# Hand-off of the attention output accumulator in PSUM bank 6 across the tensor, scalar and vector engines, second block's attention phase

A Trainium2 kernel in raw Bass, reviewed for correctness before it was run.

## The reference

~~~python
import jax, jax.numpy as jnp
from jax import lax
import numpy as np
D_MODEL = 1024
BATCH = 1
SEQ = 1024
DEPTH = 1
CHUNK = 64
Q_BLOCK = 128
SB_HEADS = 8
SB_HEAD_DIM = 64
SB_WIDTH = SB_HEADS * SB_HEAD_DIM
RW_HEADS = 8
RW_HEAD_DIM = 64
RW_WIDTH = RW_HEADS * RW_HEAD_DIM
W_LORA = 64
A_LORA = 64
G_LORA = 128
GN_EPS = RW_HEAD_DIM * 1e-5
N_BRANCH = 2
SB_COLS = 3 * SB_WIDTH
RW_COLS = 3 * RW_WIDTH + W_LORA + A_LORA + G_LORA
GATE_COLS = N_BRANCH * D_MODEL
IN_COLS = SB_COLS + RW_COLS + GATE_COLS
D_FF = ((8 * D_MODEL + 3 * 256 - 1) // (3 * 256)) * 256
RMS_EPS = 1e-6
def rms_norm(x, g):
    xf = x.astype(jnp.float32)
    y = xf * lax.rsqrt(jnp.mean(xf * xf, axis=-1, keepdims=True) + RMS_EPS)
    return (y * g).astype(x.dtype)
def token_shift(p):
    return jnp.pad(p, ((0, 0), (1, 0), (0, 0)))[:, :-1]
def stick_breaking_attention(q, k, v):
    B, S, H, Dh = q.shape
    scale = Dh ** -0.5
    outs = []
    for i in range(S // Q_BLOCK):
        q0 = i * Q_BLOCK
        kv_len = q0 + Q_BLOCK
        qb = q[:, q0:kv_len]
        kb = k[:, :kv_len]
        vb = v[:, :kv_len]
        z = jnp.einsum('bqhd,bkhd->bhqk', qb, kb).astype(jnp.float32) * scale
        t_idx = q0 + jnp.arange(Q_BLOCK)[:, None]
        s_idx = jnp.arange(kv_len)[None, :]
        strict = s_idx < t_idx
        log_fail = jnp.where(strict, jax.nn.log_sigmoid(-z), 0.0)
        after = lax.cumsum(log_fail, axis=3, reverse=True) - log_fail
        w = jnp.where(strict, jnp.exp(jax.nn.log_sigmoid(z) + after), 0.0)
        outs.append(jnp.einsum('bhqk,bkhd->bqhd', w.astype(vb.dtype), vb))
    return jnp.concatenate(outs, axis=1)
def wkv7_scan(r, decay, k, v, kk, a):
    B, S, H, N = r.shape
    def to_chunks(t):
        return t.astype(jnp.float32).transpose(1, 0, 2, 3).reshape(S // CHUNK, CHUNK, B, H, N)
    def step(state, inp):
        r_t, w_t, k_t, v_t, kk_t, a_t = inp
        sa = jnp.einsum('bhvk,bhk->bhv', state, -kk_t)
        state = (state * w_t[:, :, None, :]
                 + sa[..., None] * (kk_t * a_t)[:, :, None, :]
                 + v_t[..., None] * k_t[:, :, None, :])
        return state, jnp.einsum('bhvk,bhk->bhv', state, r_t)
    def chunk_step(state, chunk_inp):
        return lax.scan(step, state, chunk_inp)
    state0 = jnp.zeros((B, H, N, N), jnp.float32)
    _, y = lax.scan(chunk_step, state0, tuple(to_chunks(t) for t in (r, decay, k, v, kk, a)))
    return y.reshape(S, B, H, N).transpose(1, 0, 2, 3)
def rwkv7_time_mix(p, mu, w0, w_up, a0, a_up, g_up, k_k, k_a, r_k, lnx_w, lnx_b):
    B, S, _ = p.shape
    H, N = RW_HEADS, RW_HEAD_DIM
    p = p + (token_shift(p) - p) * mu
    o1, o2, o3 = RW_WIDTH, 2 * RW_WIDTH, 3 * RW_WIDTH
    r, k, v = p[..., :o1], p[..., o1:o2], p[..., o2:o3]
    xw = p[..., o3:o3 + W_LORA]
    xa = p[..., o3 + W_LORA:o3 + W_LORA + A_LORA]
    xg = p[..., o3 + W_LORA + A_LORA:]
    w_raw = (w0 + jnp.tanh(xw) @ w_up).astype(jnp.float32)
    decay = jnp.exp(-jnp.exp(-jax.nn.softplus(-w_raw) - 0.5))
    a = jax.nn.sigmoid((a0 + xa @ a_up).astype(jnp.float32))
    g = jax.nn.sigmoid(xg) @ g_up
    kk = (k * k_k).astype(jnp.float32).reshape(B, S, H, N)
    kk = kk / jnp.maximum(jnp.linalg.norm(kk, axis=-1, keepdims=True), 1e-12)
    k = k.astype(jnp.float32) * (1.0 + (a - 1.0) * k_a)
    heads = lambda t: t.astype(jnp.float32).reshape(B, S, H, N)
    r_h, k_h, v_h = heads(r), heads(k), heads(v)
    y = wkv7_scan(r_h, heads(decay), k_h, v_h, kk, heads(a))
    mean = jnp.mean(y, axis=-1, keepdims=True)
    var = jnp.mean(jnp.square(y - mean), axis=-1, keepdims=True)
    y = ((y - mean) * lax.rsqrt(var + GN_EPS)).reshape(B, S, RW_WIDTH) * lnx_w + lnx_b
    bonus = (jnp.sum(r_h * k_h * r_k, axis=-1, keepdims=True) * v_h).reshape(B, S, RW_WIDTH)
    return ((y + bonus) * g).astype(p.dtype)
def first_inputs(seed: int = 0) -> dict:
    key = jax.random.key(seed)
    ks = jax.random.split(key, 24)
    L, D = DEPTH, D_MODEL
    nrm = lambda k_, shape, s: jax.random.normal(k_, shape, jnp.float32) * s
    return {
        "x": nrm(ks[0], (BATCH, SEQ, D), 1.0),
        "norm_mix_pre": 1.0 + nrm(ks[1], (L, D), 0.1),
        "w_in": nrm(ks[2], (L, D, IN_COLS), D ** -0.5),
        "b_gate": nrm(ks[3], (L, GATE_COLS), 0.1),
        "mu_rw": jax.random.uniform(ks[4], (L, RW_COLS), jnp.float32),
        "w0": jax.random.uniform(ks[5], (L, RW_WIDTH), jnp.float32, -6.0, 0.0),
        "w_up": nrm(ks[6], (L, W_LORA, RW_WIDTH), 0.1),
        "a0": nrm(ks[7], (L, RW_WIDTH), 0.1),
        "a_up": nrm(ks[8], (L, A_LORA, RW_WIDTH), 0.5 * A_LORA ** -0.5),
        "g_up": nrm(ks[9], (L, G_LORA, RW_WIDTH), G_LORA ** -0.5),
        "k_k": 0.85 + nrm(ks[10], (L, RW_WIDTH), 0.05),
        "k_a": 1.0 + nrm(ks[11], (L, RW_WIDTH), 0.05),
        "r_k": nrm(ks[12], (L, RW_HEADS, RW_HEAD_DIM), 0.1),
        "lnx_w": 1.0 + nrm(ks[13], (L, RW_WIDTH), 0.1),
        "lnx_b": nrm(ks[14], (L, RW_WIDTH), 0.02),
        "w_sb_out": nrm(ks[15], (L, SB_WIDTH, D), SB_WIDTH ** -0.5),
        "w_rw_out": nrm(ks[16], (L, RW_WIDTH, D), RW_WIDTH ** -0.5),
        "w_o": nrm(ks[17], (L, D, D), D ** -0.5),
        "norm_mix_post": 1.0 + nrm(ks[18], (L, D), 0.1),
        "norm_ffn_pre": 1.0 + nrm(ks[19], (L, D), 0.1),
        "w_ffn_gate": nrm(ks[20], (L, D, D_FF), D ** -0.5),
        "w_ffn_up": nrm(ks[21], (L, D, D_FF), D ** -0.5),
        "w_ffn_down": nrm(ks[22], (L, D_FF, D), D_FF ** -0.5),
        "norm_ffn_post": 1.0 + nrm(ks[23], (L, D), 0.1),
    }
def first_block(x, norm_mix_pre, w_in, b_gate, mu_rw, w0, w_up, a0, a_up, g_up, k_k, k_a, r_k,
              lnx_w, lnx_b, w_sb_out, w_rw_out, w_o, norm_mix_post, norm_ffn_pre,
              w_ffn_gate, w_ffn_up, w_ffn_down, norm_ffn_post):
    B, S, D = x.shape
    for l in range(DEPTH):
        h = rms_norm(x, norm_mix_pre[l])
        proj = h @ w_in[l]
        p_sb = proj[..., :SB_COLS]
        p_rw = proj[..., SB_COLS:SB_COLS + RW_COLS]
        gates = jax.nn.sigmoid(proj[..., SB_COLS + RW_COLS:] + b_gate[l])
        q = p_sb[..., :SB_WIDTH].reshape(B, S, SB_HEADS, SB_HEAD_DIM)
        k = p_sb[..., SB_WIDTH:2 * SB_WIDTH].reshape(B, S, SB_HEADS, SB_HEAD_DIM)
        v = p_sb[..., 2 * SB_WIDTH:].reshape(B, S, SB_HEADS, SB_HEAD_DIM)
        o_sb = stick_breaking_attention(q, k, v).reshape(B, S, SB_WIDTH)
        o_rw = rwkv7_time_mix(p_rw, mu_rw[l], w0[l], w_up[l], a0[l], a_up[l], g_up[l],
                              k_k[l], k_a[l], r_k[l], lnx_w[l], lnx_b[l])
        merged = (gates[..., :D] * (o_sb @ w_sb_out[l])
                  + gates[..., D:] * (o_rw @ w_rw_out[l]))
        x = x + rms_norm(merged @ w_o[l], norm_mix_post[l])
        h = rms_norm(x, norm_ffn_pre[l])
        f = (jax.nn.silu(h @ w_ffn_gate[l]) * (h @ w_ffn_up[l])) @ w_ffn_down[l]
        x = x + rms_norm(f, norm_ffn_post[l])
    return x
MIX_WIDTH = D_MODEL
ATT_WIDTH = MIX_WIDTH // 2
GMLP_WIDTH = MIX_WIDTH - ATT_WIDTH
ATT_HEAD_DIM = 64
N_ATT_HEADS = ATT_WIDTH // ATT_HEAD_DIM
N_GMLP_GROUPS = 8
GMLP_GROUP_DIM = GMLP_WIDTH // N_GMLP_GROUPS
CHUNK_2 = 128
D_FF_2 = 2816
CONV_WIDTH = 3
EPS = 1e-6
Q_END = ATT_WIDTH
K_END = 2 * ATT_WIDTH
V_END = 3 * ATT_WIDTH
U_END = V_END + GMLP_WIDTH
G_END = U_END + GMLP_WIDTH
IN_COLS_2 = G_END + N_ATT_HEADS
def rmsnorm(x, gain):
    xf = x.astype(jnp.float32)
    y = xf * lax.rsqrt(jnp.mean(xf * xf, axis=-1, keepdims=True) + EPS)
    return y.astype(x.dtype) * gain
def forgetting_attention(q, k, v, log_f):
    B, S, H, Dh = q.shape
    nb = S // Q_BLOCK
    c = jnp.cumsum(log_f, axis=1)
    c_k = c.transpose(0, 2, 1)[:, :, None, :]
    key_pos = jnp.arange(S)
    qb = q.reshape(B, nb, Q_BLOCK, H, Dh).transpose(1, 0, 2, 3, 4)
    cb = c.reshape(B, nb, Q_BLOCK, H).transpose(1, 0, 3, 2)
    pb = key_pos.reshape(nb, Q_BLOCK)
    scale = Dh ** -0.5
    def block(args):
        qi, ci, pi = args
        logits = jnp.einsum('bqhd,bkhd->bhqk', qi, k).astype(jnp.float32) * scale
        logits = logits + ci[..., None] - c_k
        causal = pi[:, None] >= key_pos[None, :]
        logits = jnp.where(causal, logits, -jnp.inf)
        p = jax.nn.softmax(logits, axis=-1).astype(v.dtype)
        return jnp.einsum('bhqk,bkhd->bqhd', p, v)
    out = lax.map(block, (qb, cb, pb))
    return out.transpose(1, 0, 2, 3, 4).reshape(B, S, H * Dh)
def chunked_spatial_gating(u, vg, v_gain, w_s, b_s):
    B, S, G, Dg = u.shape
    nc = S // CHUNK_2
    vg = rmsnorm(vg, v_gain.reshape(G, Dg))
    vc = vg.reshape(B, nc, CHUNK_2, G, Dg)
    w = w_s * jnp.tril(jnp.ones((CHUNK_2, CHUNK_2), dtype=w_s.dtype))
    mixed = jnp.einsum('gij,bnjgd->bnigd', w, vc) + b_s.T[None, None, :, :, None]
    return (u * mixed.reshape(B, S, G, Dg)).reshape(B, S, G * Dg)
def conv_ffn(x, w_up, conv_w, conv_b, w_down):
    h = x @ w_up
    h = lax.conv_general_dilated(
        h, conv_w[:, None, :], window_strides=(1,),
        padding=[(CONV_WIDTH - 1, 0)],
        dimension_numbers=('NWC', 'WIO', 'NWC'),
        feature_group_count=h.shape[-1]) + conv_b
    a, g = jnp.split(h, 2, axis=-1)
    return (jax.nn.silu(g) * a) @ w_down
def second_inputs(seed: int = 0) -> dict:
    key = jax.random.key(seed)
    ks = jax.random.split(key, 16)
    f32 = jnp.float32
    x = jax.random.normal(ks[0], (BATCH, SEQ, D_MODEL), f32)
    norm_mix_g = 1.0 + 0.02 * jax.random.normal(ks[1], (DEPTH, D_MODEL), f32)
    w_in = jax.random.normal(ks[2], (DEPTH, D_MODEL, IN_COLS_2), f32) * D_MODEL ** -0.5
    b_forget = 2.0 + 0.5 * jax.random.normal(ks[3], (DEPTH, N_ATT_HEADS), f32)
    gmlp_norm_g = 1.0 + 0.02 * jax.random.normal(ks[4], (DEPTH, GMLP_WIDTH), f32)
    w_spatial = jax.random.normal(ks[5], (DEPTH, N_GMLP_GROUPS, CHUNK_2, CHUNK_2), f32) * CHUNK_2 ** -0.5
    b_spatial = 1.0 + 0.1 * jax.random.normal(ks[6], (DEPTH, N_GMLP_GROUPS, CHUNK_2), f32)
    w_out = jax.random.normal(ks[7], (DEPTH, MIX_WIDTH, D_MODEL), f32) * MIX_WIDTH ** -0.5
    norm_ffn_g = 1.0 + 0.02 * jax.random.normal(ks[8], (DEPTH, D_MODEL), f32)
    w_up = jax.random.normal(ks[9], (DEPTH, D_MODEL, 2 * D_FF_2), f32) * D_MODEL ** -0.5
    conv_w = jax.random.normal(ks[10], (DEPTH, CONV_WIDTH, 2 * D_FF_2), f32) * CONV_WIDTH ** -0.5
    conv_b = 0.01 * jax.random.normal(ks[11], (DEPTH, 2 * D_FF_2), f32)
    w_down = jax.random.normal(ks[12], (DEPTH, D_FF_2, D_MODEL), f32) * D_FF_2 ** -0.5
    norm_final_g = 1.0 + 0.02 * jax.random.normal(ks[13], (D_MODEL,), f32)
    return {"x": x, "norm_mix_g": norm_mix_g, "w_in": w_in, "b_forget": b_forget,
            "gmlp_norm_g": gmlp_norm_g, "w_spatial": w_spatial, "b_spatial": b_spatial,
            "w_out": w_out, "norm_ffn_g": norm_ffn_g, "w_up": w_up, "conv_w": conv_w,
            "conv_b": conv_b, "w_down": w_down, "norm_final_g": norm_final_g}
def second_block(x, norm_mix_g, w_in, b_forget, gmlp_norm_g, w_spatial, b_spatial,
              w_out, norm_ffn_g, w_up, conv_w, conv_b, w_down, norm_final_g):
    B, S, _ = x.shape
    h = x
    for layer in range(DEPTH):
        xn = rmsnorm(h, norm_mix_g[layer])
        proj = xn @ w_in[layer]
        q = proj[..., :Q_END].reshape(B, S, N_ATT_HEADS, ATT_HEAD_DIM)
        k = proj[..., Q_END:K_END].reshape(B, S, N_ATT_HEADS, ATT_HEAD_DIM)
        v = proj[..., K_END:V_END].reshape(B, S, N_ATT_HEADS, ATT_HEAD_DIM)
        log_f = jax.nn.log_sigmoid(
            (proj[..., G_END:] + b_forget[layer]).astype(jnp.float32))
        att = forgetting_attention(q, k, v, log_f)
        uv = jax.nn.gelu(proj[..., V_END:G_END])
        u = uv[..., :GMLP_WIDTH].reshape(B, S, N_GMLP_GROUPS, GMLP_GROUP_DIM)
        vg = uv[..., GMLP_WIDTH:].reshape(B, S, N_GMLP_GROUPS, GMLP_GROUP_DIM)
        sg = chunked_spatial_gating(u, vg, gmlp_norm_g[layer], w_spatial[layer], b_spatial[layer])
        mix = jnp.concatenate([att, sg], axis=-1)
        h = h + mix @ w_out[layer]
        h = h + conv_ffn(rmsnorm(h, norm_ffn_g[layer]), w_up[layer], conv_w[layer],
                         conv_b[layer], w_down[layer])
    return rmsnorm(h, norm_final_g)
def setup_inputs(seed=0):
    out = dict(first_inputs(seed))
    for name, value in second_inputs(seed + 1).items():
        if name != "x":
            out[name + "_2"] = value
    return out
def reference(
    x, norm_mix_pre, w_in, b_gate, mu_rw, w0, w_up, a0, a_up, g_up, k_k, k_a, r_k, lnx_w, lnx_b,
    w_sb_out, w_rw_out, w_o, norm_mix_post, norm_ffn_pre, w_ffn_gate, w_ffn_up, w_ffn_down,
    norm_ffn_post, norm_mix_g_2, w_in_2, b_forget_2, gmlp_norm_g_2, w_spatial_2, b_spatial_2,
    w_out_2, norm_ffn_g_2, w_up_2, conv_w_2, conv_b_2, w_down_2, norm_final_g_2,
):
    x = first_block(
        x, norm_mix_pre, w_in, b_gate, mu_rw, w0, w_up, a0, a_up, g_up, k_k, k_a, r_k, lnx_w,
        lnx_b, w_sb_out, w_rw_out, w_o, norm_mix_post, norm_ffn_pre, w_ffn_gate, w_ffn_up,
        w_ffn_down, norm_ffn_post,
    )
    return second_block(
        x, norm_mix_g_2, w_in_2, b_forget_2, gmlp_norm_g_2, w_spatial_2, b_spatial_2, w_out_2,
        norm_ffn_g_2, w_up_2, conv_w_2, conv_b_2, w_down_2, norm_final_g_2,
    )
_drawn_inputs = setup_inputs
def setup_inputs(seed=0):
    import zlib
    import numpy as np
    out = dict(_drawn_inputs(seed))
    spreads = {}
    factors = {'lnx_b': 5.214,
     'norm_mix_g_2': 5.91,
     'gmlp_norm_g_2': 8.0,
     'norm_ffn_g_2': 5.913,
     'conv_b_2': 28.655,
     'norm_final_g_2': 7.723}
    for name, (base, spread) in spreads.items():
        noise = np.random.default_rng([zlib.crc32(name.encode()), seed]).standard_normal(out[name].shape)
        drawn = base * np.exp(spread * noise) if base else spread * noise
        out[name] = __import__('jax').numpy.asarray(drawn.astype(out[name].dtype))
    for name, factor in factors.items():
        out[name] = (out[name] * factor).astype(out[name].dtype)
    return out
~~~

## The kernel before

This version failed with a data race:

~~~text
PsumBankConflict: PSUM bank conflict (core 0): PE WRITE(PS) and the earlier DVE READ(PS) both use PSUM bank 6, partitions 0-31, and nothing orders them: the earlier instruction is DVE instruction #1304 and engine PE is only synchronized with DVE instructions through #1303. Two engines may not access one 2048-byte PSUM bank within the same 32-partition quadrant at the same time, reads included and whether or not their bytes overlap (here partitions 0-63 on DVE and 0-127 on PE): the bank is one single-ported RAM per partition and the hardware does not arbitrate. On trn2 the NEFF runs to completion and NRT reports TRAINIUM_NC_ERROR_TYPE_PSUM_COLLISION (NRT_EXEC_COMPLETED_WITH_ERR, code 1004), a colliding read can return corrupted data and a colliding Activation or DVE write is mostly dropped; measured for every pairing of a PE write, an Activation read or write and a DVE read or write in one block, clean across quadrants and across banks. Order the two with a semaphore wait, or put them on different banks. (neuron-cc's scheduler fences such pairs, in a pass concourse does not run; Tile serializes the accesses to each PSUM bank.)
Prior Instruction I-7231 : DVE TensorTensor wait:S[att_o_upper]>=65 out=[dt.float32@o_sum_f0_set:[[256, 64], [1, 256]]] in=[dt.float32@PS_set+3072:[[4096, 64], [1, 256]], dt.float32@o_upper_f0_set:[[256, 64], [1, 256]]] op=AluOpType.add  update:S[att_o_summed]++1
[cut]
~~~

Parts that the change does not touch are left out, as marked.

~~~python
from contextlib import ExitStack
import concourse.bass as bass
import numpy as np
from concourse import mybir
F32 = mybir.dt.float32
F32R = mybir.dt.float32r
BF16 = mybir.dt.bfloat16
ALU = mybir.AluOpType
ACT = mybir.ActivationFunctionType
AX_X = mybir.AxisListType.X
P = 128
S = 1024
D = 1024
KT = D // P
NB = S // P
HALF = 512
HD = 64
NPAIR = 4
CH = 64
NCH = S // CH
SB_W = 512
RW_COL0 = 3 * SB_W
GATE_COL0 = RW_COL0 + 3 * SB_W + 256
DFF = 2816
FT = DFF // P
NG = FT // 2
RMS_EPS = 1e-6
GN_EPS = HD * 1e-5
KK_FLOOR = 1e-12
DECAY = float(np.exp(-0.5))
NU = 2 + 6 * NPAIR + 2 * KT
PV = 10
C_PAIR = 0
C_MU2 = C_PAIR + NPAIR * PV
C_GPRE = C_MU2 + 2
C_BGATE = C_GPRE + KT
C_FPRE = C_BGATE + 2 * KT
C_GPRE2 = C_FPRE + KT
C_FPRE2 = C_GPRE2 + KT
C_VG = C_FPRE2 + KT
N_VEC = C_VG + 4
C_CONV = N_VEC
N_COL = C_CONV + FT * 8
def build(nc, a, out):
    ctx = ExitStack()
    with ctx:
        sem_of = {}
        def sem(name):
            if name not in sem_of:
                sem_of[name] = ctx.enter_context(nc.semaphore(name))
            return sem_of[name]
        def sb(name, shape, dt=F32, scope=ctx):
            return scope.enter_context(nc.sbuf_tensor(name, shape, dt))
# ... lines 54 to 60 left out
        o_scr = nc.dram_tensor("o_scratch", [8, P, S], F32, kind="Internal").ap()
        u_scr = nc.dram_tensor("u_scratch", [NU + KT, P, S + 1], F32, kind="Internal").ap()
        x1_scr = nc.dram_tensor("x1_scratch", [P, NB, D], F32, kind="Internal").ap()
        x3_scr = nc.dram_tensor("x3_scratch", [P, NB, D], F32, kind="Internal").ap()
        x2_scr = nc.dram_tensor("x2_scratch", [P, NB, D], F32, kind="Internal").ap()
        PS = ctx.enter_context(nc.psum_tensor("PS", [P, 8, HALF], F32))
# ... lines 67 to 76 left out
        with ExitStack() as scope_B:
            T = lambda n, shape=(P, S), dt=F32: sb(n, list(shape), dt, scope_B)
# ... lines 79 to 87 left out
            with ExitStack() as scope:
# ... lines 89 to 91 left out
                HG = [sb("h_gained", [P, KT, P], scope=scope)]
            with ExitStack() as scope_att:
                T = lambda n, shape=(P, S), dt=F32: sb(n, list(shape), dt, scope_att)
# ... lines 95 to 103 left out
                wT = [T(f"weights_turned{i}", (P, 4, 2, P), F32R) for i in range(2)]
                o_up = [T(f"o_upper{i}", (HD, 2 * P)) for i in range(2)]
                o_rows = T("o_att")
            with ExitStack() as scope_rw:
                T = lambda n, shape=(P, S), dt=F32: sb(n, list(shape), dt, scope_rw)
                atrt = T("a_r_dec", (P, NB, 2, P))
                bt, kt_, bv, v_ = T("b_inc"), T("k_inc"), T("bonus_v"), T("v_mixed")
                with ExitStack() as scope_prep:
                    T = lambda n, shape=(P, S), dt=F32: sb(n, list(shape), dt, scope_prep)
# ... lines 113 to 118 left out
                with ExitStack() as scope_late:
                    T = lambda n, shape=(P, S), dt=F32: sb(n, list(shape), dt, scope_late)
                    XD = T("inverse_t", (P, 16, P))
                    nabrb = T("n_ab_rb", (P, 2, 16, P))
                    nakrk = T("n_ak_rk", (P, 20, P))
                    R = T("a_tok_nak_v", (P, 16, P))
                    tokB, tokK, tokV = (T(n, (P, NB, P)) for n in ("b_tok", "k_tok", "v_tok_rw"))
                    with ExitStack() as s1:
                        TD = sb("inverse", [P, 16, P], scope=s1)
# ... lines 128 to 131 left out
                    with ExitStack() as s1:
                        Ut, Zt = (sb(n, [P, NB, P], scope=s1) for n in ("u_tok", "z_tok"))
                        GT = sb("g_turned", [P, 2, NB, P], scope=s1)
# ... lines 135 to 146 left out
        ATT = [(h, r) for r in range(NB) for h in range(2)]
        NA = len(ATT)
        GROUPS = [(s, b0, min(b0 + 4, r + 1)) for s, (h, r) in enumerate(ATT) for b0 in range(0, r + 1, 4)]
        NGR = len(GROUPS)
# ... lines 151 to 153 left out
        SHARED = {}
# ... lines 155 to 178 left out
        with ExitStack() as scope:
            T = lambda n, shape=(P, S), dt=F32: sb(n, list(shape), dt, scope)
# ... lines 181 to 188 left out
        with ExitStack() as scope:
            T = lambda n, shape=(P, S), dt=F32: sb(n, list(shape), dt, scope)
            hnD, HG2 = T("h_normalised", (P, NB, D)), T("h_gained2", (P, KT, P))
            for_D = (None, xD, x1D, hnD, HG2, gBD, junkD[:, :])
        with ExitStack() as scope:
            T = lambda n, shape=(P, S), dt=F32: sb(n, list(shape), dt, scope)
# ... lines 195 to 204 left out
        with ExitStack() as scope:
            T = lambda n, shape=(P, S), dt=F32: sb(n, list(shape), dt, scope)
            with ExitStack() as s1:
                T = lambda n, shape=(P, S), dt=F32: sb(n, list(shape), dt, s1)
# ... lines 209 to 227 left out
            with ExitStack() as s1:
                T = lambda n, shape=(P, S), dt=F32: sb(n, list(shape), dt, s1)
# ... lines 230 to 304 left out
        ROWS = vector_rows()
        N_ROWS = [N_VEC, 4 * FT, 4 * FT]
# ... lines 307 to 393 left out
        Q_COLS = lambda p: [4 * P * i + p * P for i in range(3)]
        R_COLS = lambda p: [RW_COL0 + 4 * P * i + p * P for i in range(3)]
        UNIT_COLS = Q_COLS(0) + [RW_COL0 + 3 * SB_W, RW_COL0 + 3 * SB_W + P] + R_COLS(0)
# ... lines 397 to 405 left out
        N_MASK_STEPS = 24
        QUAD_OF = {"y32": 0, "inv32": 4, "x": 8, "rw": 12, "uz": 16, "g_step": 20, "h_step": 24}
        TAKEN_OF = {"y32": 0, "inv32": 4, "rw": 8, "g_step": 12, "h_step": 16}
        COPIED_OF = {"x": 0, "uz": 4}
        PREP_OF = {"kk": 1, "decay": 2, "rk": 3, "norm": 4, "all": 5, "bonus": 6}
# ... lines 411 to 417 left out
        UC = NU
# ... lines 419 to 422 left out
        NO = NU + KT
        HALVES_SB = 3 * KT // 2
# ... lines 425 to 555 left out
        def pool_B(e):
            for p in range(NPAIR):
# ... lines 558 to 562 left out
                def o_out(r):
                    e.wait_ge(sem("att_o_summed"), at(2 * r + 2, p, NA))
                    e.tensor_tensor(o_rows[:, r * P:(r + 1) * P], o_sum[r % 2][:, 0:P],
                                    o_sum[r % 2][:, P:2 * P], ALU.add).then_inc(sem("o_att_taken"), 1)
# ... lines 567 to 599 left out
        LAST = NPAIR - 1
# ... lines 601 to 613 left out
        def act_B(e):
# ... lines 615 to 630 left out
            for p in range(NPAIR):
# ... lines 632 to 667 left out
                def turned_H(g):
# ... lines 669 to 672 left out
                    e.activation(wT[g % 2][:, 0:b1 - b0, 0, :],
                                 PS[:, 4 + g % 2, 0:(b1 - b0) * P].rearrange("p (b t) -> p b t", t=P), ACT.Copy)\
                        .then_inc(sem("weights_turned_taken"), 1)
                def o_upper(s):
                    e.wait_ge(sem("weights_used"), at(group_end[s], p, NGR))
                    if s >= 2:
                        e.wait_ge(sem("att_o_summed"), at(s - 1, p, NA))
                    e.activation(o_up[s % 2][:, :], PS[HD:P, o_bank(s), 0:2 * P], ACT.Copy)\
                        .then_inc(sem("att_o_upper"), 1)
                kept(0)
                kept(1)
                for s in range(NA):
                    if s:
                        o_upper(s - 1)
                    for g in step_groups(s):
                        turned_H(g)
# ... lines 689 to 691 left out
                    if p and s == 8:
                        load_rw()
                o_upper(NA - 1)
                if p == 0:
                    load_rw()
# ... lines 697 to 798 left out
        def dve_B(e):
# ... lines 800 to 810 left out
            for p in range(NPAIR):
# ... lines 812 to 832 left out
                def turned_L(g):
                    s, b0, b1 = GROUPS[g]
                    e.wait_ge(sem("weights_turned_taken"), at(g + 1, p, NGR))
                    e.tensor_tensor(wT[g % 2][:, 0:b1 - b0, 1, :],
                                    PS[:, 4 + g % 2, 0:(b1 - b0) * P].rearrange("p (b t) -> p b t", t=P),
                                    f32(wT[g % 2][:, 0:b1 - b0, 0, :]), ALU.subtract).then_inc(sem("att_w_L"), 1)
                def o_add(s):
                    h, r = ATT[s]
                    e.wait_ge(sem("att_o_upper"), at(s + 1, p, NA))
                    if r >= 2:
                        e.wait_ge(sem("o_att_taken"), at(r - 1, p, NB))
                    e.tensor_tensor(o_sum[r % 2][h * HD:(h + 1) * HD, :], PS[0:HD, o_bank(s), 0:2 * P], o_up[s % 2][:, :],
                                    ALU.add).then_inc(sem("att_o_summed"), 1)
                scan_left(0)
                for s in range(NA):
                    if s + 1 < NA:
                        scan_left(s + 1)
                    if s:
                        o_add(s - 1)
                    for g in step_groups(s):
                        turned_L(g)
                    fill(att_pieces(p, s))
                o_add(NA - 1)
                if p == LAST:
                    last_wide(f, fill)
# ... lines 858 to 1045 left out
        def pe_B(e):
# ... lines 1047 to 1052 left out
            for p in range(NPAIR):
# ... lines 1054 to 1090 left out
                def use_weights(g):
# ... lines 1092 to 1094 left out
                    if b0 == 0 and s >= 2:
                        e.wait_ge(sem("att_o_summed"), at(s - 1, p, NA))
                    for b in range(b0, b1):
                        mm = e.matmul(PS[:, o_bank(s), 0:2 * P], vHL[:, b, h, :],
# ... lines 1099 to 1114 left out
                if p == 0:
                    e.wait_ge(sem("lx_ready"), 2)
                e.wait_ge(sem("att_o_summed"), at(NA, p, NA))
                e.wait_ge(s_lora, 48 * p + 48)
                wide(2, lora[0:64, 0, :], lx, rows=slice(0, 64)).then_inc(sem("lora_product"), 1)
# ... lines 1120 to 1502 left out
        UD = UC + KT
        UE = UD + 2 * KT
# ... lines 1505 to 1522 left out
        UE_END = UE + 4 * NG
# ... lines 1524 to 1693 left out
        UF = UE_END
        NF = 1 + 5 * NPAIR
        UG = UF + NF
        F_UNITS = [(part, 0) for part in range(3)]
# ... lines 1698 to 1701 left out
        c_scr = nc.dram_tensor("c_scratch", [8 * S], F32, kind="Internal").ap()
        STEPS = [(p, h, r) for p in range(NPAIR) for h in range(2) for r in range(NB)]
        NS = len(STEPS)
        SGROUPS = [(G, b0, min(b0 + 4, r + 1)) for G, (p, h, r) in enumerate(STEPS) for b0 in range(0, r + 1, 4)]
        sgroup_end = [sum(g[0] <= G for g in SGROUPS) for G in range(NS)]
        groups_of = lambda G: [g for g in range(len(SGROUPS)) if SGROUPS[g][0] == G]
        step_width = lambda G: (STEPS[G][2] + 1) * P
        S0, G0 = NPAIR * NA, NPAIR * NGR
        PH = 2 * NPAIR
        gate_phase = lambda p: 2 * p + 2 if p + 1 < NPAIR else 2 * p + 1
        gate_in = {gate_phase(p): p for p in range(NPAIR)}
        pieces_F = lambda G: (4, 4, 6, 4, 6, 4, 4, 0)[G // NB]
        MIX = (0, 1, 2, 4, 5, 6, 3, 7)
# ... lines 1715 to 1773 left out
        def pool_F(e):
# ... lines 1775 to 1801 left out
            def keys(ph):
                if ph >= 2:
                    e.wait_ge(sem("att_rows_done"), S0 + NB * (ph - 1))
                e.dma_start(c_keys[ph % 2][:, :], c_scr[ph * S:(ph + 1) * S].partition_broadcast(P))\
                    .then_inc(sem(f"F_c_keys_loaded{ph % 2}"), 16)
# ... lines 1807 to 1826 left out
                if l == 4 and gate_in.get(ph, LAST) < LAST:
                    spatial_weights(gate_in[ph] + 1)
                if l == 2 and ph - 1 in gate_in:
                    gated_out(gate_in[ph - 1])
                    spatial_bias(gate_in[ph - 1] + 1)
        def act_F(e):
            ffn_memory_free(e, "E")
            f = filler_F()
            fill = lambda n: act_fill(e, f, n)
            split_H(e, UF + 1)
            def queries_keys(ph):
                p, h = ph // 2, ph % 2
                hs = slice(h * HD, (h + 1) * HD)
                e.wait_ge(sem("q_loaded"), 16 * (NPAIR + p + 1))
                if ph >= 2:
                    e.wait_ge(sem("qk_product"), S0 + NB * (ph - 1))
                e.activation(qs_F[h][hs, :], qn_F[hs, :], ACT.Copy, scale=-HD ** -0.5).then_inc(sem("qk_H_written"), 1)
                e.wait_ge(sem("k_loaded"), 64 * (NPAIR + p + 1))
                e.activation(kH_F[h][:, :], kd_F[h][:, :], ACT.Copy).then_inc(sem("qk_H_written"), 1)
            def values(ph):
                h = ph % 2
                e.wait_ge(sem("v_att_turned"), NPAIR + ph + 1)
                if ph >= 2:
                    e.wait_ge(sem("weights_used"), G0 + sgroup_end[NB * (ph - 1) - 1])
                e.activation(vHL_F[:, :, h, 0:HD], PS[:, 7, :].rearrange("p (b d) -> p b d", d=HD), ACT.Copy)\
                    .then_inc(sem("v_att_tok"), 1)
            for i in range(8):
                fill(8)
                if i == 3:
                    e.wait_ge(sem("F_forget_loaded"), 16)
                    e.wait_ge(sem("F_forget_bias_loaded"), 16)
                    ch = Chain(e, sem("F_forget_steps"))
                    ch(e.activation(f_abs, f_raw, ACT.Abs, bias=b_fg[:, 0:1]))
                    ch(e.activation(f_abs, f_abs, ACT.Exp, scale=-1.0))
                    e.activation(f_abs, f_abs, ACT.Ln, bias=1.0).then_inc(sem("F_forget_ln"), 1)
            fill(8)
            fill(8)
            queries_keys(0)
            values(0)
            def exp(G):
                w, c = step_width(G), G % NA
                e.wait_ge(sem("att_rows_done"), S0 + G + 1)
                e.activation(prob[G % 3][:, 0:w], prob[G % 3][:, 0:w], ACT.Exp, scale=-1.0,
                             bias=neg_max[:, c:c + 1], accum_out=den[:, c:c + 1]).then_inc(sem("F_exp"), 1)
            def turned_H(g):
                G, b0, b1 = SGROUPS[g]
                e.wait_ge(sem("weights_turned"), G0 + g + 1)
                if g >= 2:
                    e.wait_ge(sem("weights_used"), G0 + g - 1)
                e.activation(wT_F[g % 2][:, 0:b1 - b0, 0, :],
                             PS[:, 4 + g % 2, 0:(b1 - b0) * P].rearrange("p (b t) -> p b t", t=P), ACT.Copy)\
                    .then_inc(sem("weights_turned_taken"), 1)
            def o_upper(G):
                e.wait_ge(sem("weights_used"), G0 + sgroup_end[G])
                if G >= 2:
                    e.wait_ge(sem("att_o_summed"), S0 + G - 1)
                e.activation(o_up_F[G % 2][:, :], o_part(G)[HD:P, :], ACT.Copy).then_inc(sem("att_o_upper"), 1)
            def gelu(p):
                for i, t in enumerate((vg_F, u_F)):
                    e.wait_ge(sem(f"F_gate_loaded{i}"), 16 * p + 16)
                    e.activation(t[:, :], t[:, :], ACT.Gelu_apprx_tanh).then_inc(sem("F_gate_scalar"), 1)
            def vg_taken(p, half):
                e.wait_ge(sem("F_gate_product"), 5 * p + 2 + half)
                if p and half == 0:
                    e.wait_ge(sem("F_gate_product"), 5 * p)
                e.activation(vg_tok[:, half * HALF:(half + 1) * HALF], PS[:, 7, :], ACT.Copy)\
                    .then_inc(sem("F_gate_scalar"), 1)
            def vg_squares_of(p):
                e.wait_ge(sem("F_gate_scalar"), 6 * p + 4)
                if p:
                    e.wait_ge(sem("F_gated_stored"), 16 * p)
                e.activation(gated[:, :], vg_tok[:, :], ACT.Square).then_inc(sem("F_gate_scalar"), 1)
            def vg_root(p):
                e.wait_ge(sem("F_gate_vector"), 6 * p + 2)
                e.activation(vg_sd[:, :], vg_ss[:, :], ACT.Sqrt, scale=1.0 / HD, bias=eps[:, 0:1])\
                    .then_inc(sem("F_gate_scalar"), 1)
            exp(0)
            exp(1)
            for G in range(NS):
                ph, l = G // NB, G % NB
                for g in groups_of(G):
                    turned_H(g)
                if G:
                    o_upper(G - 1)
                if G + 2 < NS:
                    exp(G + 2)
                fill(pieces_F(G))
                if ph + 1 < PH:
                    if l == 1:
                        queries_keys(ph + 1)
                    if l == 2:
                        values(ph + 1)
                if ph in gate_in:
                    p = gate_in[ph]
                    if l == 2:
                        gelu(p)
                    if l == 3:
                        vg_taken(p, 0)
                    if l == 4:
                        vg_taken(p, 1)
                        vg_squares_of(p)
                    if l == 5:
                        vg_root(p)
                if ph == PH - 1 and 3 <= l <= 5:
                    for j in (2 * l - 6, 2 * l - 5):
                        mix_H(e, j)
                if ph == PH - 1 and l == 0:
                    fill(0)
            o_upper(NS - 1)
            e.wait_ge(sem("o_att_taken"), NPAIR * NB + NS)
            mix_H(e, 6)
            e.wait_ge(sem("F_gate_vector"), 6 * NPAIR)
            mix_H(e, 7)
        mix_src = lambda j: (o_rows_F[LAST % 2][:, :], gated[:, :])[j - 6] if j >= 6 else f32(hL[:, j, :])
        def mix_H(e, j):
            if j < 6:
                e.wait_ge(s_o[(0, 0, 1, 2, 2, 3)[j]], 48)
            e.activation(hH[:, j, :], mix_src(j), ACT.Copy).then_inc(sem("merged_H"), 1)
        def mix_L(e, j):
            e.wait_ge(sem("merged_H"), KT + j + 1)
            e.tensor_tensor(hL[:, j, :], mix_src(j), f32(hH[:, j, :]), ALU.subtract).then_inc(sem("merged_L"), 1)
        o_part = lambda G: PS[:, 6, 2 * P * (G % 2):2 * P * (G % 2 + 1)]
        def dve_F(e):
            ffn_memory_free(e, "E")
            f = filler_F()
            fill = lambda n: dve_fill(e, f, n)
            ch = Chain(e, sem("F_dve_steps"))
            split_L(e, UF + 1)
            ch(e.memset(ones_row, 1.0))
            def queries_keys(ph):
                h = ph % 2
                hs, other = slice(h * HD, (h + 1) * HD), slice((1 - h) * HD, (2 - h) * HD)
                e.wait_ge(sem("qk_H_written"), 4 * NPAIR + 2 * ph + 1)
                e.scalar_tensor_tensor(out=qs_F[h][other, :], in0=qn_F[hs, :], scalar=-HD ** -0.5,
                                       in1=f32(qs_F[h][hs, :]), op0=ALU.mult, op1=ALU.subtract)\
                    .then_inc(sem("qkv_split"), 1)
                e.wait_ge(sem("qk_H_written"), 4 * NPAIR + 2 * ph + 2)
                e.tensor_tensor(kL_F[h][:, :], kd_F[h][:, :], f32(kH_F[h][:, :]), ALU.subtract)\
                    .then_inc(sem("qkv_split"), 1)
            def values(ph):
                h = ph % 2
                e.wait_ge(sem("v_att_tok"), NPAIR + ph + 1)
                e.tensor_tensor(vHL_F[:, :, h, HD:P], PS[:, 7, :].rearrange("p (b d) -> p b d", d=HD),
                                f32(vHL_F[:, :, h, 0:HD]), ALU.subtract).then_inc(sem("qkv_split"), 1)
            for i in range(8):
                fill(8)
                if i == 3:
                    e.wait_ge(sem("F_forget_loaded"), 16)
                    e.wait_ge(sem("F_forget_bias_loaded"), 16)
                    e.wait_ge(sem("F_forget_ln"), 1)
                    ch(e.tensor_scalar(f_raw, f_raw, b_fg[:, 0:1], 0.0, ALU.add, ALU.min))
                    ch(e.tensor_tensor(f_raw, f_raw, f_abs, ALU.subtract))
                    e.tensor_tensor_scan(c_row, ones_row, f_raw, 0.0, ALU.mult, ALU.add).then_inc(sem("F_c_summed"), 1)
            fill(8)
            fill(8)
            queries_keys(0)
            values(0)
            def logits(G):
                ph, w, c = G // NB, step_width(G), G % NA
                if G % NB == 0:
                    e.wait_ge(sem(f"F_c_keys_loaded{ph % 2}"), 16 * (ph // 2 + 1))
                e.wait_ge(sem("qk_product"), S0 + G + 1)
                if G >= 3:
                    e.wait_ge(sem("weights_turned"), G0 + sgroup_end[G - 3])
                e.tensor_tensor_reduce(prob[G % 3][:, 0:w], bank2(2)[:, 0:w], c_keys[ph % 2][:, 0:w], 1.0, 3e38,
                                       ALU.add, ALU.min, neg_max[:, c:c + 1]).then_inc(sem("att_rows_done"), 1)
            def invert(G):
                c = G % NA
                e.wait_ge(sem("F_exp"), G + 1)
                e.reciprocal(inv_den[:, c:c + 1], den[:, c:c + 1]).then_inc(sem("F_den_inverse"), 1)
            def turned_L(g):
                G, b0, b1 = SGROUPS[g]
                e.wait_ge(sem("weights_turned_taken"), G0 + g + 1)
                e.tensor_tensor(wT_F[g % 2][:, 0:b1 - b0, 1, :],
                                PS[:, 4 + g % 2, 0:(b1 - b0) * P].rearrange("p (b t) -> p b t", t=P),
                                f32(wT_F[g % 2][:, 0:b1 - b0, 0, :]), ALU.subtract).then_inc(sem("att_w_L"), 1)
            def o_add(G):
                h = STEPS[G][1]
                e.wait_ge(sem("att_o_upper"), S0 + G + 1)
                e.tensor_tensor(o_sum_F[G % 2][h * HD:(h + 1) * HD, :], o_part(G)[0:HD, :], o_up_F[G % 2][:, :], ALU.add)\
                    .then_inc(sem("att_o_summed"), 1)
            def o_out(G):
                p, h, r = STEPS[G]
                hs = slice(h * HD, (h + 1) * HD)
                e.wait_ge(sem("att_o_summed"), S0 + G + 1)
                if G % NA == 0 and p >= 2:
                    e.wait_ge(sem("o_att_stored"), 16 * (NPAIR + p - 1))
                e.tensor_tensor(o_rows_F[p % 2][hs, r * P:(r + 1) * P], o_sum_F[G % 2][hs, 0:P],
                                o_sum_F[G % 2][hs, P:2 * P], ALU.add).then_inc(sem("o_att_taken"), 1)
            def spatial_taken(p):
                e.wait_ge(sem("F_gate_product"), 5 * p + 1)
                e.tensor_tensor(wspT[:, :, :], PS[:, 7, 0:2 * P].rearrange("p (g i) -> p g i", g=2),
                                keep_F[:, :].rearrange("p (o i) -> p o i", o=1).to_broadcast([P, 2, P]), ALU.mult)\
                    .then_inc(sem("F_gate_vector"), 1)
            def vg_sums(p):
                e.wait_ge(sem("F_gate_scalar"), 6 * p + 5)
                e.tensor_reduce(vg_ss[:, :], gated[:, :].rearrange("p (x d) -> p x d", d=HD), AX_X, ALU.add)\
                    .then_inc(sem("F_gate_vector"), 1)
            def vg_normalised(p):
                e.wait_ge(sem("F_gate_scalar"), 6 * p + 6)
                ch(e.reciprocal(vg_rs[:, :], vg_sd[:, :]))
                v3 = vg_tok[:, :].rearrange("p (x d) -> p x d", d=HD)
                e.tensor_tensor(v3, v3, vg_rs[:, :].rearrange("p (x o) -> p x o", o=1).to_broadcast([P, 16, HD]), ALU.mult)\
                    .then_inc(sem("F_gate_vector"), 1)
            def gate_out(p, half):
                hf = slice(half * HALF, (half + 1) * HALF)
                e.wait_ge(sem("F_gate_product"), 5 * p + 4 + half)
                if half == 0:
                    e.wait_ge(sem("F_spatial_bias"), 32 * p + 32)
                e.scalar_tensor_tensor(out=gated[:, hf].rearrange("p (b i) -> p b i", i=P),
                                       in0=PS[:, 7, :].rearrange("p (b i) -> p b i", i=P),
                                       scalar=cols[:, C_VG + p:C_VG + p + 1],
                                       in1=bsp[:, :].rearrange("p (o i) -> p o i", o=1).to_broadcast([P, 4, P]),
                                       op0=ALU.mult, op1=ALU.add).then_inc(sem("F_gate_vector"), 1)
                e.wait_ge(sem("F_gate_vector"), 6 * p + 4 + half)
                if half == 0:
                    ch(e.tensor_tensor(gated[:, hf], gated[:, hf], u_F[:, hf], ALU.mult))
                else:
                    e.tensor_tensor(gated[:, hf], gated[:, hf], u_F[:, hf], ALU.mult).then_inc(sem("F_gate_vector"), 1)
            logits(0)
            logits(1)
            logits(2)
            invert(0)
            for G in range(NS):
                ph, l = G // NB, G % NB
                if G + 1 < NS:
                    invert(G + 1)
                for g in groups_of(G):
                    turned_L(g)
                if G >= 2:
                    o_out(G - 2)
                if G:
                    o_add(G - 1)
                if G + 3 < NS:
                    logits(G + 3)
                fill(pieces_F(G))
                if l == 0 and ph - 1 in gate_in:
                    gate_out(gate_in[ph - 1], 1)
                if ph in gate_in and l == 1:
                    spatial_taken(gate_in[ph])
                if ph + 1 < PH:
                    if l == 1:
                        queries_keys(ph + 1)
                    if l == 2:
                        values(ph + 1)
                if ph in gate_in:
                    if l == 5:
                        vg_sums(gate_in[ph])
                    if l == 6:
                        vg_normalised(gate_in[ph])
                    if l == 7:
                        gate_out(gate_in[ph], 0)
                if ph == PH - 1 and 3 <= l <= 5:
                    for j in (2 * l - 6, 2 * l - 5):
                        mix_L(e, j)
                if ph == PH - 1 and l == 0:
                    fill(0)
            o_out(NS - 2)
            o_add(NS - 1)
            o_out(NS - 1)
            gate_out(LAST, 1)
            mix_L(e, 6)
            mix_L(e, 7)
        def pe_F(e):
            f = filler_F()
            fill = lambda n: pe_fill(e, f, n)
            blk = lambda b: slice(b * P, (b + 1) * P)
            e.wait_ge(sem("block_L"), since("E", "block_L", NB))
            for i in range(10):
                fill(8)
            e.wait_ge(sem("masks_written"), since("F", "masks_written", 1))
            def turn_values(ph):
                p, h = ph // 2, ph % 2
                hs = slice(h * HD, (h + 1) * HD)
                e.wait_ge(sem("v_loaded"), 16 * (NPAIR + p + 1))
                for b in range(NB):
                    mm = e.transpose(PS[:, 7, b * HD:(b + 1) * HD], vf_F[hs, blk(b)], ident[hs, hs])
                mm.then_inc(sem("v_att_turned"), 1)
            def bank7_free(p):
                e.wait_ge(sem("F_gate_vector"), 6 * p + 5)
            def turn_spatial(p):
                if p:
                    bank7_free(p - 1)
                e.wait_ge(sem("qkv_split"), 5 * NPAIR + 3 * (gate_phase(p) + 1))
                e.wait_ge(sem("F_spatial_loaded"), 16 * p + 16)
                for g in range(2):
                    mm = e.transpose(PS[:, 7, blk(g)], wsp[:, g, :], ident[:, :])
                mm.then_inc(sem("F_gate_product"), 1)
            def turn_vg(p, half):
                if half:
                    e.wait_ge(sem("F_gate_scalar"), 6 * p + 3)
                else:
                    e.wait_ge(sem("F_gate_scalar"), 6 * p + 1)
                for b in range(4):
                    mm = e.transpose(PS[:, 7, blk(b)], vg_F[:, blk(4 * half + b)], ident[:, :])
                mm.then_inc(sem("F_gate_product"), 1)
            def mix_tokens(p, half):
                e.wait_ge(sem("F_gate_vector"), 6 * p + 3 + half)
                for g in range(2):
                    hs = slice(g * HD, (g + 1) * HD)
                    for b in range(4 * half, 4 * half + 4):
                        mm = e.matmul(PS[hs, 7, blk(b % 4)], vg_tok[:, b * P + g * HD:b * P + (g + 1) * HD],
                                      wspT[:, g, :], start=True, stop=True)
                mm.then_inc(sem("F_gate_product"), 1)
            def z_of(G):
                p, h, r = STEPS[G]
                w, q = step_width(G), qs_F[h][:, r * P:(r + 1) * P]
                if r == 0:
                    e.wait_ge(sem("qkv_split"), 5 * NPAIR + 3 * (G // NB) + 2)
                if G:
                    e.wait_ge(sem("att_rows_done"), S0 + G)
                for x0 in range(0, w, HALF):
                    x1 = min(w, x0 + HALF)
                    z = PS[:, 2 + x0 // HALF, 0:x1 - x0]
                    e.matmul(z, q, kH_F[h][:, x0:x1], start=True, stop=False, skip_group_check=True)
                    e.matmul(z, q, kL_F[h][:, x0:x1], start=False, stop=True, skip_group_check=True)
                e.matmul(PS[:, 2 + r // 4, (r % 4) * P:(r % 4 + 1) * P], ident_F[:, :], bar_F[:, :],
                         start=False, stop=True, skip_group_check=True).then_inc(sem("qk_product"), 1)
            def turn_weights(g):
                G, b0, b1 = SGROUPS[g]
                e.wait_ge(sem("weights_written"), S0 + G + 1)
                if g >= 2:
                    e.wait_ge(sem("att_w_L"), G0 + g - 1)
                for b in range(b0, b1):
                    mm = e.transpose(PS[:, 4 + g % 2, (b - b0) * P:(b - b0 + 1) * P], prob[G % 3][:, blk(b)],
                                     ident[:, :])
                mm.then_inc(sem("weights_turned"), 1)
            def use_weights(g):
                G, b0, b1 = SGROUPS[g]
                p, h, r = STEPS[G]
                if r == 0:
                    e.wait_ge(sem("qkv_split"), 5 * NPAIR + 3 * (G // NB) + 3)
                e.wait_ge(sem("att_w_L"), G0 + g + 1)
                if b0 == 0 and G >= 2:
                    e.wait_ge(sem("att_o_summed"), S0 + G - 1)
                for b in range(b0, b1):
                    mm = e.matmul(o_part(G), vHL_F[:, b, h, :],
                                  wT_F[g % 2][:, b - b0, :, :].rearrange("p x t -> p (x t)"),
                                  start=(b == 0), stop=(b == r))
                mm.then_inc(sem("weights_used"), 1)
            turn_values(0)
            z_of(0)
            z_of(1)
            z_of(2)
            for G in range(NS):
                ph, l = G // NB, G % NB
                for g in groups_of(G):
                    turn_weights(g)
                if G + 3 < NS:
                    z_of(G + 3)
                if l == 0 and ph - 1 in gate_in:
                    mix_tokens(gate_in[ph - 1], 1)
                if ph in gate_in and l == 1:
                    turn_spatial(gate_in[ph])
                if l == 2 and ph + 1 < PH:
                    if ph in gate_in:
                        e.wait_ge(sem("F_gate_vector"), 6 * gate_in[ph] + 1)
                    elif ph - 1 in gate_in:
                        bank7_free(gate_in[ph - 1])
                    else:
                        e.wait_ge(sem("qkv_split"), 5 * NPAIR + 3 * (ph + 1))
                    turn_values(ph + 1)
                if ph in gate_in:
                    p = gate_in[ph]
                    if l == 3:
                        if ph + 1 < PH:
                            e.wait_ge(sem("qkv_split"), 5 * NPAIR + 3 * (ph + 2))
                        else:
                            e.wait_ge(sem("F_gate_vector"), 6 * p + 1)
                        turn_vg(p, 0)
                    if l == 4:
                        turn_vg(p, 1)
                    if l == 7:
                        e.wait_ge(sem("F_gate_scalar"), 6 * p + 4)
                        mix_tokens(p, 0)
                fill(pieces_F(G))
                for g in groups_of(G):
                    use_weights(g)
            mix_tokens(LAST, 1)
            assert not f.left()
        UH = UG + 2 * KT
        def sp_G(e):
            sp_rows(e, UG, w_out2, 1, MIX)
        def pool_G(e):
            e.wait_ge(sem("merged_L"), 2 * KT)
            res_dma(e, "G", x2_scr, x3_scr, for_G)
        def act_G(e):
            act_rows(e, "G", UG, for_G, False)
        def dve_G(e):
            dve_rows(e, "G", UG, for_G, False, C_FPRE2)
        def pe_G(e):
            def ready(k, b):
                if b == 0:
                    e.wait_ge(sem("merged_L"), KT + k + 1)
                if k == 0:
                    if b == 0:
                        e.wait_ge(s_evac, 2 * (NO + NF))
                        e.wait_ge(sem("att_o_summed"), S0 + NS)
                    if b == 3:
                        bank = 6 * NPAIR - 1
                        e.wait_ge(sem("F_gate_vector"), bank)
            pe_rows(e, "G", UG, hH, hL, ready)
            pe_turn(e, "G", for_G)
        def sp_H(e):
            sp_ffn(e, "H", "G", UH, w_up2, DFF, w_up2, 0, w_down2)
            load_unit(e, UH + 4 * NG, w_in[:, :, 0:P])
            for b in range(NB):
                e.wait_ge(sem("block_normalised"), since("H", "block_normalised", b + 1))
                e.dma_start(out_tok[:, b, :], yacc[:, b, :]).then_inc(sem("output_stored"), 16)
            e.wait_ge(sem("output_stored"), 16 * NB)
        def pool_H(e):
            ffn_memory_free(e, "G")
            res_dma(e, "H", x3_scr, None, for_E, a["norm_final_g_2"])
        def act_H(e):
            act_ffn(e, "H", "G", UH, True)
# ... lines 2242 to 2309 left out
def kernel(**inputs):
# ... lines 2311 to 2314 left out
    for name, value in inputs.items():
        v = np.ascontiguousarray(value)
        arrays[f"in_{name}"] = v
        aps[name] = nc.dram_tensor(f"in_{name}", v.shape, F32, kind="ExternalInput").ap()
    out = nc.dram_tensor("out_0", [1, S, D], F32, kind="ExternalOutput").ap()
# ... lines 2320 to 2323 left out
~~~

## The change

The second block's attention steps now all accumulate into one 256-column region of PSUM bank 6, instead of alternating between the two halves of that bank. The tensor engine may start step G only after step G-1's output has been read out by the scalar engine (upper 64 partitions) and the vector engine (lower 64). To keep that stricter hand-off from stalling, both readers drain the previous step's output before they turn to the current step's transposed weights.

~~~diff
--- before.py
+++ after.py
@@ -1903,12 +1903,12 @@
             exp(0)
             exp(1)
             for G in range(NS):
                 ph, l = G // NB, G % NB
+                if G:
+                    o_upper(G - 1)
                 for g in groups_of(G):
                     turned_H(g)
-                if G:
-                    o_upper(G - 1)
                 if G + 2 < NS:
                     exp(G + 2)
                 fill(pieces_F(G))
                 if ph + 1 < PH:
@@ -1944,9 +1944,9 @@
             e.activation(hH[:, j, :], mix_src(j), ACT.Copy).then_inc(sem("merged_H"), 1)
         def mix_L(e, j):
             e.wait_ge(sem("merged_H"), KT + j + 1)
             e.tensor_tensor(hL[:, j, :], mix_src(j), f32(hH[:, j, :]), ALU.subtract).then_inc(sem("merged_L"), 1)
-        o_part = lambda G: PS[:, 6, 2 * P * (G % 2):2 * P * (G % 2 + 1)]
+        o_part = lambda G: PS[:, 6, 0:2 * P]
         def dve_F(e):
             ffn_memory_free(e, "E")
             f = filler_F()
             fill = lambda n: dve_fill(e, f, n)
@@ -2050,14 +2050,14 @@
             for G in range(NS):
                 ph, l = G // NB, G % NB
                 if G + 1 < NS:
                     invert(G + 1)
+                if G:
+                    o_add(G - 1)
                 for g in groups_of(G):
                     turned_L(g)
                 if G >= 2:
                     o_out(G - 2)
-                if G:
-                    o_add(G - 1)
                 if G + 3 < NS:
                     logits(G + 3)
                 fill(pieces_F(G))
                 if l == 0 and ph - 1 in gate_in:
@@ -2156,10 +2156,10 @@
                 p, h, r = STEPS[G]
                 if r == 0:
                     e.wait_ge(sem("qkv_split"), 5 * NPAIR + 3 * (G // NB) + 3)
                 e.wait_ge(sem("att_w_L"), G0 + g + 1)
-                if b0 == 0 and G >= 2:
-                    e.wait_ge(sem("att_o_summed"), S0 + G - 1)
+                if b0 == 0 and G:
+                    e.wait_ge(sem("att_o_summed"), S0 + G)
                 for b in range(b0, b1):
                     mm = e.matmul(o_part(G), vHL_F[:, b, h, :],
                                   wT_F[g % 2][:, b - b0, :, :].rearrange("p x t -> p (x t)"),
                                   start=(b == 0), stop=(b == r))
~~~

## The check

The check is the build for the chip, then a run in the instruction-level simulator with its race detector on. The run must end, and the outputs must be finite and agree with the reference within bounds. The ways it can end:

A. it passes
B. a data race: two accesses to the same memory (SBUF, PSUM or DRAM) that nothing orders, a PSUM bank conflict among them
C. a semaphore race: a wait that different increments can meet, or an increment or clear that is not ordered with a wait and can change what the wait sees
D. deadlock or hang: instructions wait on each other for ever, whether the build finds the cycle, the simulator stops, or the run times out
E. NaN or inf turns up in an output or on the way
F. wrong values: finite, but they differ from the reference by more than the check allows
G. a read of memory that was never written or still holds another tile's data, or an access out of bounds
H. the build refuses the kernel: no space, an operand or instruction that the hardware rules do not allow, or a check of the builder such as low-precision accumulation
I. the chip stops the program with an error

## The review, before the run

**Bank 6 (the earlier failure).** The old error paired `o_add(0)` (DVE wait `att_o_upper>=65`) with the PE write of step 1 into the bank's other half. Half-bank alternation is not legal on a wait of `S0 + G - 1` alone.

- PE now waits `att_o_summed >= S0 + G` at `b0 == 0`. With S0 = 64, step 1 waits for 65, which is exactly the increment of `o_add(0)`.
- `o_add(G-1)` itself waits `att_o_upper >= S0 + G`, so the ACT read of partitions 64-127 is covered transitively.
- The second group of a step (r >= 4) continues the same accumulation, with `start=(b == 0)` only on the first matmul.
- G = 0 has no new wait, but that write already got past the detector.
- `pe_G` waits `S0 + NS`, which the final `o_add(NS - 1)` meets.

**Deadlock.**
- PE `use_weights(G)` needs `o_add(G-1)`, which needs `o_upper(G-1)`, which needs `use_weights(G-1)`. That chain runs strictly backwards.
- In DVE trip G, `invert(G+1)` needs `exp(G+1)`, issued in ACT trip G-1. `o_add(G-1)` still precedes DVE `fill` of trip G, as before.
- In ACT, `o_upper(G-1)` now precedes `turned_H`. PE issues `turn_weights(G)` after `use_weights(G-1)`, so this adds no new dependency.
- For a two-group step, `turned_H(g+1)` needs only `use_weights(g-1)`, from step G-1. No cycle found.

**Small buffers.**
- `o_up_F[G%2]`: `o_upper(G)` waits `S0 + G - 1`, so `o_add(G-2)` has finished reading. Safe.
- `o_sum_F[G%2]`: `o_out(G)` waits `S0 + G + 1` on its own engine's semaphore, so the read after write is fenced.
- The reverse direction is weaker than before. Formerly `o_out(G-1)` waited for `o_add(G-1)`, which followed `o_out(G-2)`, so `o_add(G)` was fenced from that older read. Now `o_add(G-1)` comes before `o_out(G-2)`, and `o_add(G)` follows with mainly DVE program order. This is a same-engine write after read on an in-order queue, with `logits` in between until the tail. It should be harmless, unless the detector demands a semaphore there.

**Banks 4 and 5.** `turn_weights(g)` waits `att_w_L >= G0 + g - 1`. DVE reads only after `weights_turned_taken`. Unchanged and safe.

**Banks 2 and 3.** `z_of(G)` waits for `logits(G-1)` through `att_rows_done`. Safe.

**Bank 7.** The old run stopped at step 1, so it did not exercise the interleaved gating. Gate phases are 2, 4, 6 and 7.
- Per pair, `F_gate_vector` rises by 6, `F_gate_scalar` by 6 and `F_gate_product` by 5.
- `turn_spatial` waits for `values` of that phase. `turn_values` waits `6p+1`. `turn_vg` waits for the next `values`, or `6p+1` in phase 7.
- Half 1 of `turn_vg` waits `6p+3`. `mix_tokens` half 0 waits scalar `6p+4` and vector `6p+3`; half 1 waits vector `6p+4`.
- `bank7_free` is `6p+5`, the last PSUM read. `pe_G` uses 23, which is 6·3+5. All consistent.

**Filler counts.** 80 + 8·(4+4+6+4+6+4+4) = 336 = 21·16, matching `NF = 21`. Each pair's units finish a phase before use.

**Numerics.** Scores are negated, the row minimum serves as the exp bias, and the `vH/vL × wH/wL` quarters are summed in `o_add` and `o_out`. The change alters no arithmetic. The gate's steps (normalise, mix, gain, bias, times u) give the same result as the reference.

**Least trust.** The `o_sum_F` reuse between `o_out(G-2)` and `o_add(G)`, then the elided SP and Pool DMA code serving steps past 1. `o_att_stored`, for instance, has increments from successive pairs whose ordering is not visible.

Chances: A 0.63, B 0.14, C 0.04, D 0.06, E 0.02, F 0.06, G 0.02, H 0.02, I 0.01.

Forecast: A.

## The result

The version failed with a data race.

~~~text
RaceCondition: Single-core race (core 0)
WRITE(o_sum_f0) without proper synchronization with prior op READ(o_sum_f0) which is DVE instruction #1312, but this WRITE is only synchronized with DVE instructions through #1311.
Prior Instruction I-7246 : DVE TensorTensor wait:S[att_o_summed]>=65 out=[dt.float32@o_att_f0_set:[[1024, 64], [1, 128]]] in=[dt.float32@o_sum_f0_set:[[256, 64], [1, 128]], dt.float32@o_sum_f0_set+128:[[256, 64], [1, 128]]] op=AluOpType.add  update:S[o_att_taken]++1
Current Instruction I-7255 : DVE TensorTensor wait:S[att_o_upper]>=67 out=[dt.float32@o_sum_f0_set:[[256, 64], [1, 256]]] in=[dt.float32@PS_set+3072:[[4096, 64], [1, 256]], dt.float32@o_upper_f0_set:[[256, 64], [1, 256]]] op=AluOpType.add  update:S[att_o_summed]++1
~~~

## The repair

A later version passed the same check. Against the failing version:

~~~diff
--- before.py
+++ after.py
@@ -1997,18 +1997,20 @@
             def turned_L(g):
                 G, b0, b1 = SGROUPS[g]
                 e.wait_ge(sem("weights_turned_taken"), G0 + g + 1)
                 e.tensor_tensor(wT_F[g % 2][:, 0:b1 - b0, 1, :],
                                 PS[:, 4 + g % 2, 0:(b1 - b0) * P].rearrange("p (b t) -> p b t", t=P),
                                 f32(wT_F[g % 2][:, 0:b1 - b0, 0, :]), ALU.subtract).then_inc(sem("att_w_L"), 1)
             def o_add(G):
                 h = STEPS[G][1]
                 e.wait_ge(sem("att_o_upper"), S0 + G + 1)
+                if G >= 2:
+                    e.wait_ge(sem("o_att_taken"), NPAIR * NB + G - 1)
                 e.tensor_tensor(o_sum_F[G % 2][h * HD:(h + 1) * HD, :], o_part(G)[0:HD, :], o_up_F[G % 2][:, :], ALU.add)\
                     .then_inc(sem("att_o_summed"), 1)
             def o_out(G):
                 p, h, r = STEPS[G]
                 hs = slice(h * HD, (h + 1) * HD)
                 e.wait_ge(sem("att_o_summed"), S0 + G + 1)
                 if G % NA == 0 and p >= 2:
                     e.wait_ge(sem("o_att_stored"), 16 * (NPAIR + p - 1))
                 e.tensor_tensor(o_rows_F[p % 2][hs, r * P:(r + 1) * P], o_sum_F[G % 2][hs, 0:P],
~~~

## Why

**The fault.** The change moved the two readers of bank 6 ahead of the reads of the turned weights in their loop trips. On the vector engine, `o_add(G - 1)` now comes before `turned_L` and `o_out(G - 2)`. That removed the ordering that the vector engine had, in the reported case its only one, between reading one of the two `o_sum_F` buffers and writing it again.

**The two instructions.** S0 is `NPAIR * NA` = 4·16 = 64.
- The prior instruction waits `att_o_summed>=65`. `o_out(G)` waits `S0 + G + 1`, so this is `o_out(0)`, which reads `o_sum_F[0]`. It runs in trip 2.
- The current instruction waits `att_o_upper>=67`. `o_add(G)` waits `S0 + G + 1`, so this is `o_add(2)`, which writes `o_sum_F[0]` again. It runs in trip 3.

Both steps have h = 0, so both use partitions 0-63. This is the first reuse of either buffer.

**Why it was ordered before.** In the old order, trip 2 ran `o_out(0)` and then `o_add(1)`. Trip 3 ran `o_out(1)` and then `o_add(2)`. `o_out(1)` waits `att_o_summed` >= 66, the increment of `o_add(1)`. That wait brings the vector engine's known progress past `o_add(1)`, and therefore past `o_out(0)`.

**Why it is not ordered now.** Trip 2 runs `invert(3)`, `o_add(1)`, `turned_L(2)`, `o_out(0)`. Trip 3 runs `invert(4)`, `o_add(2)`, and only later `o_out(1)`. The fence now sits behind the write it used to protect. It also reaches only `o_add(1)`, which now precedes `o_out(0)`.

What remains is the wait inside `o_add(2)` on `att_o_upper`:
- `o_upper(2)` waits for `weights_used` of step 2.
- `use_weights(2)` waits `att_w_L` >= `G0 + 3`, the increment of `turned_L(2)`.
- `use_weights(2)` also waits `att_o_summed` >= `S0 + 2`, the increment of `o_add(1)`.

The latest vector instruction on that chain is `turned_L(2)`, the one directly before `o_out(0)`. This matches the message: the read is #1312 and the write is synchronized only through #1311.

The printed waits in between reach no further. `logits(5)`, `values(1)` and `invert(4)` wait on work that depends on vector instructions issued before `o_out(0)`. The waits inside the filler pieces are not shown. The message says they do not cover it either.

**The repair.** The diff adds two lines and nothing else:

`if G >= 2:` / `e.wait_ge(sem("o_att_taken"), NPAIR * NB + G - 1)`

The first block leaves `o_att_taken` at `NPAIR * NB` = 32, one increment per row block and pair. Each `o_out` adds one, so `o_out(G - 2)` brings it to 32 + G - 1. For `o_add(2)` the wait is 33, exactly the increment of `o_out(0)`.

`o_out(G - 2)` stands in trip G and `o_add(G)` in trip G + 1, or after the loop for the last step. The wait always looks back in the same queue and cannot block itself. It waits for completion of the actual reader, so it creates the missing order and does not merely hide it.

The bank 6 part of the change is not at fault. The repaired version keeps the single region, the `S0 + G` wait on the tensor engine and the moved readers, and it passed.

**Not settled.** Moving `o_out(G - 2)` ahead of `o_add(G - 1)` should restore the old fence as well. That is not run.

## On a chip

Harm on a chip is not shown and seems unlikely. "VectorE: DVE Perf Modes" in the Trainium skill measures stale data for a same-engine read after write between consecutive instructions with no semaphore, and says one intervening vector instruction removes it; here the hazard is a write after read, with several vector instructions in between. That page gives no measurement of a same-engine write after read, so the failure rests on the checker's demand for an explicit order.

## The review in hindsight

The review found the exact place and the exact mechanism. It wrote that "`o_add(G)` was fenced from that older read" in the old order and that "`o_add(G)` follows with mainly DVE program order" in the new one. It also named this `o_sum_F` reuse first under least trust.

It stopped short in the next step: "It should be harmless, unless the detector demands a semaphore there." For a chip that is not contradicted. For the check, the condition after "unless" was the deciding one, and it was left open. The forecast then went to A, with 0.14 on B.

The printed code gave evidence on that condition. The vector engine waits on its own increments in several places:
- `o_out` waits on `att_o_summed`, which `o_add` raises on the same engine.
- `gate_out` waits `F_gate_vector` >= `6 * p + 4 + half` before its second instruction.
- Shorter sequences go through `Chain(e, sem("F_dve_steps"))`.

Those cases are reads after writes. They show that in those places this kernel does not lean on vector program order, which is a hint and no proof for a write after a read.

Following the waits of `o_add(2)` back to `turned_L(2)`, one instruction short of `o_out(0)`, would have shown that the printed waits behind its own wait do not reach the read; only the waits that are not printed, the filler's among them, would then have been left in doubt. The review's checks of bank 6 and of deadlock agree with the version that passed, which differs only by the added wait in `o_add`.

## What to carry to other kernels

When instructions on one engine are reordered, list the waits that sat between each buffer's last read and its next write, and check that they still come before the write and still reach past the read. A fence can be incidental, carried by a wait meant for another purpose, and moving a line can remove it without touching any semaphore. This race detector does not accept program order on the vector engine as ordering a write after a read. For each buffer that a compute instruction writes again, check that waits or explicit drains before that write reach every instruction that reads the old contents, on whichever engine it runs.
